# Two-layer trunk of LRU, retention and spatial gating for 512 tokens

A Trainium2 kernel in Tile, and a series of changes to it. Each change is traced through the code, then its result is given.

The kernel keeps the residual stream in `hT`, features on partitions and 512 tokens along the free axis, and runs two layers over it. Weight chunks are fetched in the order of `plan()` through two `raw` slots and split into a high and a low part, so `mm3` forms each product from three matmuls in a PSUM bank. `step` issues one block of matmuls, then due entries of `side`, then up to three background operations from `bg`, then the eviction of the block. Large tiles share slots by tag: `a0` to `a39`, `qk`, `qq` and `qt` have one slot each, while tags of `tp` have one to four. Data dependencies and the release of slots order the engines; a normalised, transposed `hT` goes to `out` at the end.

## The inputs

The reference program's inputs, by name, type and shape:

~~~text
x: float32 [1, 512, 1024]
p: float32 [2, 1, 512, 256]
positions: int32 [1, 512]
mix_norm: float32 [2, 1024]
w_in: float32 [2, 1024, 6144]
lru_conv_w: float32 [2, 4, 768]
lru_conv_b: float32 [2, 768]
lru_w_a: float32 [2, 8, 96, 96]
lru_b_a: float32 [2, 768]
lru_w_x: float32 [2, 8, 96, 96]
lru_b_x: float32 [2, 768]
lru_lambda: float32 [2, 768]
ret_norm: float32 [2, 768]
sgu_ln_g: float32 [2, 512]
sgu_ln_b: float32 [2, 512]
sgu_w_s: float32 [2, 4, 128, 128]
sgu_b_s: float32 [2, 4, 128]
w_out: float32 [2, 2048, 1024]
ple_norm: float32 [2, 1024]
w_ple_gate: float32 [2, 1024, 1024]
w_ple_proj: float32 [2, 256, 1024]
final_norm: float32 [1024]
~~~

## The kernel

This version passes the check below.

~~~python
from collections import deque
from contextlib import ExitStack
import numpy as np
import concourse.bass as bass
import concourse.tile as tile
from concourse import mybir
from concourse._compat import with_exitstack
F32 = mybir.dt.float32
F32R = mybir.dt.float32r
I32 = mybir.dt.int32
AF = mybir.ActivationFunctionType
ALU = mybir.AluOpType
P = 128
DM, S, DEPTH = 1024, 512, 2
KD = DM // P
NH, DH = 6, 128
D_LRU, D_RET, D_SGU = 768, 768, 512
RET_DECAY = 1.0 - 2.0 ** (-5.0 - np.arange(6))
CHUNK_DECAY = [float(x) for x in RET_DECAY**128]
OFF = {"xl": 0, "gl": 768, "q": 1536, "k": 2304, "v": 3072, "gr": 3840, "u": 4608, "vs": 5120, "gs": 5632}
EPS = 1e-6
LB, NB = 96, 8
LRU_AT = {0: 0, 1: 1, 3: 2}
LRU_GROUPS = [(0, 1, 2), (3, 4, 5), (6, 7)]
RSQRT_MAGIC = 1597463007.0
ROUND = 12582912.0
V_MIX, V_PLE, V_FIN, V_CW, V_CB, V_BA, V_BX, V_LAM, V_RN = 0, 16, 32, 40, 88, 100, 116, 132, 148
V_LG, V_LB, NVEC = 160, 168, 176
LOOK = 4
WARM = 11
def plan():
    out = []
    for l in range(DEPTH):
        out += [(l, "in", OFF["xl"] + P * f, 1024) for f in range(6)]
        for c in range(2):
            out += [(l, "inv", (OFF["vs"] + 256 * c, kh), 1024) for kh in range(2)]
        for c in range(4):
            if c in LRU_AT:
                out += [(l, "lg", LRU_AT[c], 2 * LB * len(LRU_GROUPS[LRU_AT[c]]))]
            out += [(l, "in", OFF["u"] + P * c, 1024), (l, "in", OFF["gs"] + P * c, 1024)]
        for h in range(NH):
            if h % 2 == 0:
                out += [(l, "inv", (OFF["v"] + P * h, kh), 1024) for kh in range(2)]
            if h == 0:
                out += [(l, "osg", f, 1024) for f in range(4)]
            out += [(l, "in", OFF[n] + P * h, 1024) for n in ("k", "q", "gr")]
        out += [(l, "in", OFF["gl"] + P * f, 1024) for f in range(6)]
        for f in range(0, 8, 2):
            out += [(l, "oret", f, 768), (l, "oret", f + 1, 768), (l, "olru", f, 768), (l, "olru", f + 1, 768)]
        out += [(l, "p", 0, 1024)]
        for f in range(8):
            out += [(l, "gate", P * f, 1024)]
            if f % 4 == 0:
                out += [(l, "pp", f // 4, 1024)]
    return out
def rows(chunk):
    return LB if chunk[1] == "lg" else P
SLOTS = [
    {"y": range(0, 16), "xc": list(range(16, 28)) + list(range(36, 40)), "lru": range(16, 28), "sgu": range(28, 36), "ret": range(28, 40), "p": range(32, 36)},
    {"y": range(16, 32), "xc": range(0, 16), "lru": range(0, 12), "sgu": range(32, 40), "ret": list(range(32, 40)) + list(range(12, 16)), "p": range(0, 4)},
    {"y": range(0, 0)},
]
@with_exitstack
def trunk(ctx, tc, a):
    nc = tc.nc
    cp = ctx.enter_context(tc.tile_pool(name="cp", bufs=1))
    wp = ctx.enter_context(tc.tile_pool(name="wp", bufs=4))
    tp = ctx.enter_context(tc.tile_pool(name="tp", bufs=2))
    ps = ctx.enter_context(tc.tile_pool(name="ps", bufs=4, space=bass.MemoryType.PSUM))
    V, SC, G, T = nc.vector, nc.scalar, nc.gpsimd, nc.tensor
    def f32(t):
        return t.bitcast(F32)
    def act_tiles(slots, name):
        t = [cp.tile([P, S], F32R, tag=f"a{s}", name=f"{name}{i}") for i, s in enumerate(slots)]
        return list(zip(t[0::2], t[1::2]))
    chunks = plan()
    offs = np.concatenate([[0], np.cumsum([rows(c) * c[3] for c in chunks])])
    st = {"raw": 0, "cv": 0, "use": 0}
    raws, ready = {}, {}
    def halves(i, n):
        return [slice(0, n // 2), slice(n // 2, n)] if i < 2 else [slice(0, n)]
    def emit_raw():
        i = st["raw"]
        n, m = chunks[i][3], rows(chunks[i])
        r = wp.tile([P, 1024], F32, tag="raw", name=f"raw{i}", bufs=2)
        src = a["wall"][int(offs[i]) : int(offs[i + 1])].rearrange("(p c) -> p c", p=m)
        for c in halves(i, n):
            nc.sync.dma_start(out=r[:m, c], in_=src[:, c])
        raws[i] = r
        st["raw"] += 1
    def emit_cv():
        i = st["cv"]
        l, kind, _, n = chunks[i]
        r = raws.pop(i)
        if kind == "p":
            x = act_tiles(SLOTS[l]["p"], f"p{l}_")
            for k in range(2):
                SC.copy(x[k][0], r[:, S * k : S * k + S])
                V.tensor_sub(x[k][1], r[:, S * k : S * k + S], f32(x[k][0]))
            ready[i] = x
        else:
            hi = wp.tile([P, 1024], F32R, tag="whi", name=f"whi{i}")
            lo = wp.tile([P, 1024], F32R, tag="wlo", name=f"wlo{i}")
            m = rows(chunks[i])
            for c in halves(i, n):
                if i < 2:
                    V.tensor_copy(hi[:m, c], r[:m, c])
                else:
                    SC.copy(hi[:m, c], r[:m, c])
                V.tensor_sub(lo[:m, c], r[:m, c], f32(hi[:m, c]))
            ready[i] = (hi, lo)
        st["cv"] += 1
    def prefetch(upto):
        while st["cv"] < min(upto, len(chunks)):
            while st["raw"] < min(st["cv"] + 2, len(chunks)):
                emit_raw()
            emit_cv()
    def take(l, kind, idx):
        i = st["use"]
        assert chunks[i][:3] == (l, kind, idx), (chunks[i], l, kind, idx)
        prefetch(i + 1)
        st["use"] += 1
        return ready.pop(i)
    bg = deque()
    side = []
    def step(pe, evict=None, look=LOOK, n_bg=3, pre=None):
        prefetch(st["use"] + look)
        pe()
        for e in side:
            e[0] -= 1
        while side and side[0][0] <= 0:
            side.pop(0)[1]()
        for _ in range(min(n_bg, len(bg))):
            bg.popleft()()
        if pre:
            pre()
        if evict:
            evict()
    def drain():
        while bg:
            bg.popleft()()
    def mm3(out, wh, wl, xh, xl, first, last):
        T.matmul(out, wh, xh, start=first, stop=False)
        T.matmul(out, wh, xl, start=False, stop=False)
        T.matmul(out, wl, xh, start=False, stop=last)
    def bank(tag="mm", bufs=4, shape=(P, S), name="acc"):
        return ps.tile(list(shape), F32, tag=tag, name=name, bufs=bufs)
    cst = cp.tile([P, 4], F32, name="cst")
    V.memset(cst[:, 0:1], float(np.float32(np.pi / 2)))
    V.memset(cst[:, 1:2], 1e-34)
    SC.activation(cst[:, 2:3], cst[:, 0:1], AF.Square)
    vec = cp.tile([P, NVEC], F32, name="vec")
    nc.scalar.dma_start(out=vec, in_=a["vecs"])
    hT = cp.tile([P, KD, S], F32, name="hT")
    for d in range(KD):
        nc.sync.dma_start(out=hT[:, d, :], in_=a["xT"][:, d, :])
        if d < 2:
            emit_raw()
    spt = tp.tile([P, S], F32, tag="r0", name="spt", bufs=3)
    lam, *sp_tmp = [spt[:, 2 * NB * i : 2 * NB * i + 2 * NB] for i in range(5)]
    nc.sync.dma_start(out=lam, in_=a["vecs"][:, V_LAM : V_LAM + 2 * NB])
    ident = cp.tile([P, P], F32, name="ident")
    nc.sync.dma_start(out=ident, in_=a["ident"])
    inv = cp.tile([P, 2], F32, name="inv")
    nc.sync.dma_start(out=inv, in_=a["rope_c"])
    retc = cp.tile([P, 3 * NH], F32, name="retc")
    nc.sync.dma_start(out=retc, in_=a["ret_c"])
    posi = tp.tile([P, S], I32, tag="m2", name="posi")
    nc.sync.dma_start(out=posi, in_=a["positions"].partition_broadcast(P))
    ones = cp.tile([P, P], F32, name="ones")
    V.memset(ones, 1.0)
    mask = cp.tile([P, P], F32, name="mask")
    G.affine_select(mask, ones, pattern=[[1, P]], compare_op=ALU.is_ge, fill=0.0, base=0, channel_multiplier=-1)
    onesr = cp.tile([P, P], F32R, name="onesr")
    V.tensor_copy(onesr, ones)
    warm = bank("o", 1, name="warm")
    for _ in range(WARM):
        T.matmul(warm[:, :P], ones, ones, start=True, stop=True)
    def ret_c(i, h):
        return retc[:, NH * i + h : NH * i + h + 1]
    def col(base, i):
        return vec[:, base + i : base + i + 1]
    def rsqrt(v, n):
        y = tp.tile([P, n], F32, tag="rs_y", name="rs_y", bufs=4)
        t = tp.tile([P, n], F32, tag="rs_t", name="rs_t", bufs=4)
        V.tensor_scalar(y.bitcast(I32), v.bitcast(I32), -0.5, RSQRT_MAGIC, op0=ALU.mult, op1=ALU.add)
        for _ in range(3):
            V.tensor_mul(t, y, y)
            V.scalar_tensor_tensor(t, t, -0.5, v, op0=ALU.mult, op1=ALU.mult)
            V.scalar_tensor_tensor(y, t, 1.5, y, op0=ALU.add, op1=ALU.mult)
        return y
    nrm = {}
    def norm_tile(d, wbase, x):
        h = hT[:, d, :]
        if x is not None:
            SC.activation(x[d][0], h, AF.Copy, scale=col(wbase, d))
            V.scalar_tensor_tensor(x[d][1], h, col(wbase, d), f32(x[d][0]), op0=ALU.mult, op1=ALU.subtract)
        norm_square(d, slice(0, S))
    def norm_square(d, c):
        n = c.stop - c.start
        sq = tp.tile([P, S], F32, tag="sq", name=f"sq{d}")
        SC.activation(sq[:, :n], hT[:, d, c], AF.Square)
        if d == 0:
            nrm["acc"] = tp.tile([P, S], F32, tag="nacc", name="nacc", bufs=1)
            nrm["sq0"] = sq
        elif d == 1:
            V.tensor_add(nrm["acc"], nrm["sq0"], sq)
        else:
            if n < S and d == KD - 1:
                nrm["last"] = sq
            else:
                (V if d == KD - 1 else G).tensor_add(nrm["acc"][:, c], nrm["acc"][:, c], sq[:, :n])
    def norm_stat(t0=0, nt=4, diag=True):
        v = tp.tile([P, nt], F32, tag="nv", name="nv")
        if diag:
            pst = bank("st", 1, (P, 4), name="nst")
            for t in range(nt):
                T.matmul(pst[:, t : t + 1], nrm["acc"][:, P * (t0 + t) : P * (t0 + t) + P], ones[:, 0:1], start=True, stop=True)
            V.tensor_scalar(v, pst, 1.0 / DM, EPS, op0=ALU.mult, op1=ALU.add)
        else:
            pst = [bank(tag, 1, (P, 1), name="nst" + tag) for tag in ("st", "o")]
            for t in range(nt):
                T.matmul(pst[t], nrm["acc"][:, P * (t0 + t) : P * (t0 + t) + P], ones[:, 0:1], start=True, stop=False)
            for t in range(nt):
                T.matmul(pst[t], nrm["last"][:, P * t : P * t + P], ones[:, 0:1], start=False, stop=True)
            for t in range(nt):
                V.tensor_scalar(v[:, t : t + 1], pst[t], 1.0 / DM, EPS, op0=ALU.mult, op1=ALU.add)
        r = rsqrt(v, nt)
        if not diag:
            return r
        rh = tp.tile([P, 4], F32R, tag="rh", name="rh")
        rl = tp.tile([P, 4], F32R, tag="rl", name="rl")
        V.tensor_copy(rh, r)
        V.tensor_sub(rl, r, f32(rh))
        nrm["dg"] = [tp.tile([P, S], F32R, tag=t, name="n" + t, bufs=b) for t, b in (("dg", 1), ("sq", 2))]
        for x, dg in zip((rh, rl), nrm["dg"]):
            for t in range(4):
                V.tensor_scalar(dg[:, P * t : P * t + P], ident, f32(x)[:, t : t + 1], None, op0=ALU.mult)
        nrm["r"] = r
    def norm_bcast():
        R = bank("st", 1, name="nR")
        T.matmul(R, onesr, nrm["dg"][0], start=True, stop=False)
        T.matmul(R, onesr, nrm["dg"][1], start=False, stop=True)
        nrm["R"] = tp.tile([P, S], F32, tag="R", name="R", bufs=1)
        SC.copy(nrm["R"], R)
        rn = tp.tile([P, 8], F32, tag="rn", name="rn")
        V.tensor_copy(rn[:, 0:4], nrm["r"])
        V.tensor_mul(rn[:, 4:8], nrm["r"], nrm["r"])
        nrm["rn"] = rn
    def feat_steps(l, y, kinds, evicts, look=LOOK, n_bg=3, mid=None):
        accs = []
        def pe():
            ws = [take(l, *k) for k in kinds]
            for _ in kinds:
                accs.append(bank())
            for k in range(KD):
                for acc, (wh, wl) in zip(accs, ws):
                    mm3(acc, wh[:, P * k : P * k + P], wl[:, P * k : P * k + P], *y[k], k == 0, k == KD - 1)
            if mid:
                mid()
        step(pe, lambda: [e(acc) for e, acc in zip(evicts, accs)], look=look, n_bg=n_bg)
    def tok_steps(l, y, off, evict):
        ws = []
        for th in range(2):
            accs = []
            def pe():
                if not ws:
                    ws.extend([take(l, "inv", (off, 0)), take(l, "inv", (off, 1))])
                acc = bank(shape=(P, 2, 256))
                accs.append(acc)
                for j in range(2):
                    t = slice(P * (2 * th + j), P * (2 * th + j) + P)
                    for k in range(KD):
                        wh, wl = ws[k // 4]
                        c = slice(256 * (k % 4), 256 * (k % 4) + 256)
                        mm3(acc[:, j, :], y[k][0][:, t], y[k][1][:, t], wh[:, c], wl[:, c], k == 0, k == KD - 1)
            step(pe, lambda: evict(th, accs[0]), look=LOOK if th == 0 else LOOK - 2)
    def split_to(x, src, e=None):
        SC.copy(x[0], src)
        (e or V).tensor_sub(x[1], src, f32(x[0]))
    def silu_scaled(acc, name):
        x = tp.tile([P, S], F32, tag="sg", name=f"sx{name}", bufs=3)
        V.tensor_mul(x, acc, nrm["R"])
        g = tp.tile([P, S], F32, tag="sgm", name=f"sg{name}", bufs=1)
        SC.activation(g, x, AF.Sigmoid)
        V.tensor_mul(x, x, g)
        return x
    cosT = cp.tile([P, S], F32, name="cosT")
    sinT = cp.tile([P, S], F32, name="sinT")
    def parts(x, bits, n):
        out = []
        for _ in range(n):
            if x == 0.0:
                break
            e = np.floor(np.log2(x))
            q = 2.0 ** (e - bits + 1)
            h = np.floor(x / q) * q
            out.append(float(h))
            x -= h
        return out
    def rope_tables():
        ang = tp.tile([P, S], F32, tag="m2", name="ang")
        n1 = tp.tile([P, S], F32, tag="r0", name="n1", bufs=3)
        n2 = tp.tile([P, S], F32, tag="r1", name="n2", bufs=3)
        big = 2 * np.pi * 2.0**14
        c1 = parts(big, 9, 5)
        c2 = parts(2 * np.pi, 9, 5)
        tmp = cp.tile([P, S], F32, tag="qk", name="angt")
        p2 = float(np.float32(2 * np.pi))
        def red(n, c, out=ang, x=ang):
            return lambda: V.scalar_tensor_tensor(out, n, -c, x, op0=ALU.mult, op1=ALU.add)
        def first():
            V.tensor_copy(ang, posi)
            V.tensor_scalar(ang, ang, inv[:, 0:1], None, op0=ALU.mult)
        def rnd(n, m, x=ang):
            def f():
                V.tensor_scalar(n, x, float(1.0 / m), ROUND, op0=ALU.mult, op1=ALU.add)
                V.tensor_scalar(n, n, -ROUND, None, op0=ALU.add)
            return f
        def last():
            V.tensor_scalar(ang, ang, float(np.float32(3.1415925)), -float(np.float32(3.1415925)), op0=ALU.min, op1=ALU.max)
            SC.activation(sinT, ang, AF.Sin, scale=inv[:, 1:2])
            SC.activation(n1, ang, AF.Abs)
            SC.activation(cosT, n1, AF.Sin, scale=-1.0, bias=cst[:, 0:1])
        ops = [first, rnd(n1, big), red(n1, c1[0]), red(n1, c1[1])]
        ops += [red(n1, c1[2], out=tmp), red(n1, c1[3], out=tmp, x=tmp), rnd(n2, 2 * np.pi, x=tmp), red(n2, c2[0])]
        ops += [red(n1, c1[2]), red(n2, c2[1]), red(n1, c1[3]), red(n2, c2[2]), red(n1, c1[4]), red(n2, c2[3]), red(n2, c2[4])]
        ops += [rnd(n1, 2 * np.pi), red(n1, p2), red(n1, 2 * np.pi - p2), last]
        return ops
    sp4 = cp.tile([P, 2 * NB], F32, name="sp4")
    spm8 = cp.tile([P, 2 * NB], F32, name="spm8")
    def softplus():
        e, d, s, q = sp_tmp
        V.tensor_scalar(d, lam, -1.0, None, op0=ALU.mult)
        V.tensor_tensor(e, lam, d, op=ALU.max)
        SC.activation(e, e, AF.Exp, scale=-1.0)
        V.tensor_scalar(s, e, 2.0, None, op0=ALU.add)
        V.reciprocal(s, s)
        V.tensor_mul(s, s, e)
        V.tensor_mul(q, s, s)
        V.tensor_scalar(e, q, 1.0 / 17, 1.0 / 15, op0=ALU.mult, op1=ALU.add)
        for k in (13, 11, 9, 7, 5, 3, 1):
            V.tensor_mul(e, e, q)
            V.tensor_scalar(e, e, 1.0 / k, None, op0=ALU.add)
        V.tensor_mul(e, e, s)
        V.tensor_scalar(d, d, 0.0, None, op0=ALU.max)
        V.scalar_tensor_tensor(d, e, 2.0, d, op0=ALU.mult, op1=ALU.add)
        V.tensor_scalar(sp4, d, 4.0, None, op0=ALU.mult)
        V.tensor_scalar(spm8, d, -8.0, None, op0=ALU.mult)
    y = act_tiles(SLOTS[0]["y"], "y0_")
    norm_tile(0, V_MIX, y)
    prefetch(1)
    for d in range(1, KD):
        norm_tile(d, V_MIX, y)
    def norm_finish():
        norm_stat()
        norm_bcast()
    for l in range(DEPTH):
        U = cp.tile([LB, NB, S], F32, tag="U", name="U")
        xc = act_tiles(SLOTS[l]["xc"], f"xc{l}_")
        def blocks(c):
            at = P * c
            while at < P * c + P:
                b, r = divmod(at, LB)
                n = min(LB - r, P * c + P - at)
                yield b, r, at - P * c, n
                at += n
        def conv(c):
            def f(acc):
                u = tp.tile([P, S], F32, tag="r1", name=f"xcv{c}", bufs=3)
                xs = tp.tile([P, S], F32, tag="sg", name=f"xs{c}", bufs=3)
                V.tensor_mul(xs, acc, nrm["R"])
                SC.activation(u, xs, AF.Identity, scale=col(V_CW, l * 24 + 18 + c), bias=col(V_CB, l * 6 + c))
                for j in range(1, 4):
                    V.scalar_tensor_tensor(u[:, j:], xs[:, : S - j], col(V_CW, l * 24 + 6 * (3 - j) + c), u[:, j:], op0=ALU.mult, op1=ALU.add)
                for b, r, r0, n in blocks(c):
                    nc.scalar.dma_start(out=U[r : r + n, b, :], in_=u[r0 : r0 + n, :])
                for b in range(NB):
                    if P * c < LB * b + LB <= P * c + P:
                        def sp(b=b):
                            SC.copy(xc[b][0][:LB], U[:, b, :])
                            V.tensor_sub(xc[b][1][:LB], U[:, b, :], f32(xc[b][0])[:LB])
                        bg.append(sp)
            return f
        feat_steps(l, y, [("in", 0), ("in", P)], [conv(0), conv(1)], mid=norm_finish)
        for c in range(2, 6):
            feat_steps(l, y, [("in", P * c)], [conv(c)])
            if l == 0 and c == 2:
                softplus()
                bg.extend(rope_tables())
        rn = nrm["rn"]
        bs = cp.tile([P, 512], F32, tag="qk", name="bs")
        ws = cp.tile([P, 4, P], F32, tag="qq", name="ws")
        bt = cp.tile([P, 512], F32, tag="qt", name="bt")
        nc.sync.dma_start(out=bs, in_=a["sgu_b_s"][l].partition_broadcast(P))
        nc.sync.dma_start(out=ws, in_=a["wsT"][l])
        G.affine_select(ws, ws, pattern=[[0, 4], [1, P]], compare_op=ALU.is_ge, fill=0.0, base=0, channel_multiplier=-1)
        vs = [tp.tile([P, 4, 256], F32, tag="v4", name=f"vs{c}") for c in range(2)]
        bst = tp.tile([P, 4, 2, 6], F32, tag="bst", name="bst", bufs=1)
        mv = tp.tile([P, 4, 2], F32, tag="mv", name="mv", bufs=1)
        def vs_evict(c):
            def f(th, acc):
                SC.copy(vs[c][:, 2 * th : 2 * th + 2, :], acc)
                def stats():
                    for j in range(2):
                        V.bn_stats(bst[:, 2 * th + j, c, :], vs[c][:, 2 * th + j, :])
                bg.append(stats)
            return f
        def ln_apply():
            for t in range(4):
                V.bn_aggr(mv[:, t, :], bst[:, t, :, :])
            vv = tp.tile([P, 4], F32, tag="nv", name="lnv")
            V.tensor_mul(vv, mv[:, :, 1], rn[:, 4:8])
            V.tensor_scalar(vv, vv, EPS, None, op0=ALU.add)
            r = rsqrt(vv, 4)
            V.tensor_mul(r, r, rn[:, 0:4])
            for c in range(2):
                for t in range(4):
                    V.tensor_scalar(vs[c][:, t, :], vs[c][:, t, :], mv[:, t, 0:1], r[:, t : t + 1], op0=ALU.subtract, op1=ALU.mult)
        def bias_rows():
            rs = bank("o", 1, name="rs")
            T.matmul(rs, ones, ws.rearrange("p a b -> p (a b)"), start=True, stop=True)
            for c in range(4):
                g = slice(P * c, P * c + P)
                V.scalar_tensor_tensor(bt[:, g], rs[:, g], col(V_LB, 4 * l + c), bs[:, g], op0=ALU.mult, op1=ALU.add)
        def lru_group(g):
            rts, Ts, sTs, wsg = {}, {}, {}, []
            grp = LRU_GROUPS[g]
            def gate_step(gate, b):
                accs = []
                def pe():
                    if not wsg:
                        wsg.extend(take(l, "lg", g))
                    acc = (bank("sc", 2) if gate else bank())[:LB]
                    accs.append(acc)
                    c = LB * (gate * len(grp) + b - grp[0])
                    mm3(acc, wsg[0][:LB, c : c + LB], wsg[1][:LB, c : c + LB], xc[b][0][:LB], xc[b][1][:LB], True, True)
                def ev():
                    t = tp.tile([P, S], F32, tag=f"r{gate}", name=f"rg{gate}{b}", bufs=3)[:LB]
                    SC.activation(t, accs[0], AF.Sigmoid, bias=col(V_BA if gate == 0 else V_BX, l * NB + b)[:LB])
                    if gate == 0:
                        rts[b] = t
                    else:
                        V.tensor_mul(U[:, b, :], U[:, b, :], t)
                step(pe, ev, look=LOOK if (gate == 0 and b == grp[0]) else LOOK - 1, n_bg=1)
            for b in grp:
                for gate in range(2):
                    gate_step(gate, b)
            def tanh_exp():
                for b in grp:
                    Ts[b] = tp.tile([P, S], F32, tag="r1", name=f"lT{b}", bufs=3)[:LB]
                    SC.activation(Ts[b], rts[b], AF.Tanh, scale=sp4[:LB, l * NB + b : l * NB + b + 1])
                for b in grp:
                    SC.activation(rts[b], rts[b], AF.Exp, scale=spm8[:LB, l * NB + b : l * NB + b + 1])
            def sqrts():
                for o, b in enumerate(grp):
                    sTs[b] = tp.tile([P, S], F32, tag="sq" if o < 2 else "dg", name=f"sT{b}", bufs=2 if o < 2 else 1)[:LB]
                    SC.activation(sTs[b], Ts[b], AF.Sqrt, bias=cst[:LB, 1:2])
            def recur(b):
                def f():
                    u, A = U[:, b, :], rts[b]
                    V.scalar_tensor_tensor(A, A, 1.0, Ts[b], op0=ALU.add, op1=ALU.mult)
                    V.tensor_scalar(A, A, -1.0, 1.0, op0=ALU.mult, op1=ALU.add)
                    V.scalar_tensor_tensor(Ts[b], A, 1.0, sTs[b], op0=ALU.add, op1=ALU.mult)
                    V.tensor_mul(u, u, Ts[b])
                    V.tensor_tensor_scan(u, A, u, 0.0, op0=ALU.mult, op1=ALU.add)
                return f
            bg.extend([tanh_exp, sqrts] + [recur(b) for b in grp])
        for c in range(2):
            tok_steps(l, y, OFF["vs"] + 256 * c, vs_evict(c))
        bg.append(ln_apply)
        drain()
        bias_rows()
        sm = act_tiles(SLOTS[l]["sgu"], f"sm{l}_")
        for c in range(4):
            hold = {}
            def mix():
                mx = bank("o", 1, (P, 4, P), name="mx")
                for n in range(4):
                    T.matmul(mx[:, n, :], vs[c // 2][:, n, P * (c % 2) : P * (c % 2) + P], ws[:, c, :], start=True, stop=True)
                m1 = tp.tile([P, 4, P], F32, tag="nacc", name=f"m1_{c}", bufs=1)
                b = bt[:, P * c : P * c + P].unsqueeze(1).to_broadcast([P, 4, P])
                V.scalar_tensor_tensor(m1, mx, col(V_LG, 4 * l + c), b, op0=ALU.mult, op1=ALU.add)
                m1 = m1.rearrange("p a b -> p (a b)")
                V.tensor_mul(m1, m1, nrm["R"])
                hold["m1"] = m1
            def u_ev(acc):
                hold["m2"] = tp.tile([P, S], F32, tag="m2", name=f"m2_{c}")
                V.tensor_mul(hold["m2"], hold["m1"], acc)
            def g_ev(acc):
                sg = silu_scaled(acc, f"s{c}")
                m2 = hold["m2"]
                def fin(c=c):
                    V.tensor_mul(m2, m2, sg)
                    split_to(sm[c], m2)
                bg.append(fin)
            if c in LRU_AT:
                drain()
                lru_group(LRU_AT[c])
            feat_steps(l, y, [("in", OFF["u"] + P * c)], [u_ev], mid=mix)
            feat_steps(l, y, [("in", OFF["gs"] + P * c)], [g_ev])
        def sgu_out():
            for f in range(4):
                accs = []
                def pe():
                    wh, wl = take(l, "osg", f)
                    for j in range(2):
                        acc = bank()
                        accs.append(acc)
                        for k in range(4):
                            c = slice(256 * k + P * j, 256 * k + P * j + P)
                            mm3(acc, wh[:, c], wl[:, c], *sm[k], k == 0, k == 3)
                def ev():
                    for j in range(2):
                        d = 2 * f + j
                        V.tensor_add(hT[:, d, :], hT[:, d, :], accs[j])
                step(pe, ev)
        rm = None
        v4 = None
        for h in range(NH):
            if h % 2 == 0:
                v4 = tp.tile([P, 4, 256], F32, tag="v4", name=f"v{h}")
                tok_steps(l, y, OFF["v"] + P * h, lambda th, acc: SC.copy(v4[:, 2 * th : 2 * th + 2, :], acc))
            if h == 0:
                drain()
                sgu_out()
                rm = act_tiles(SLOTS[l]["ret"], f"rm{l}_")
            hd = {}
            def rope_ev(nm):
                def f(acc):
                    t = cp.tile([P, S], F32, tag="qt", name=f"rt{nm}{h}")
                    o = cp.tile([P, S], F32, tag="q" + nm, name=f"{nm}{h}")
                    V.tensor_mul(t[0:64, :], acc[64:128, :], sinT[64:128, :])
                    V.tensor_mul(t[64:128, :], acc[0:64, :], sinT[0:64, :])
                    V.tensor_mul(o, acc, cosT)
                    V.tensor_add(o, o, t)
                    hd[nm] = o
                return f
            def g_ev(acc):
                hd["sg"] = silu_scaled(acc, f"r{h}")
            feat_steps(l, y, [("in", OFF["k"] + P * h)], [rope_ev("k")])
            feat_steps(l, y, [("in", OFF["q"] + P * h)], [rope_ev("q")])
            def scores(h=h, hd=hd):
                k, q = hd["k"], hd["q"]
                kf = tp.tile([P, 8], F32, tag="kf", name=f"kf{h}")
                V.tensor_scalar(kf[:, 0:4], rn[:, 4:8], ret_c(0, h), None, op0=ALU.mult)
                V.tensor_scalar(kf[:, 4:8], rn[:, 4:8], ret_c(1, h), None, op0=ALU.mult)
                b = bank("sc", 2, (P, 4, P), name="sc")
                t = bank("sc", 2, (P, 4, P), name="kt")
                s = tp.tile([P, 4, P], F32, tag="r1", name=f"s{h}", bufs=3)
                kn = tp.tile([P, 4, P], F32, tag="r0", name=f"kn{h}", bufs=3)
                for n in range(3):
                    T.transpose(t[:, n, :], k[:, P * n : P * n + P], ident)
                for n in range(4):
                    c = slice(P * n, P * n + P)
                    T.matmul(b[:, n, :], k[:, c], q[:, c], start=True, stop=True)
                for n in range(3):
                    SC.activation(kn[:, n, :], t[:, n, :], AF.Copy, scale=kf[:, 4 + n : 5 + n])
                for n in range(4):
                    V.scalar_tensor_tensor(s[:, n, :], b[:, n, :], kf[:, n : n + 1], mask, op0=ALU.mult, op1=ALU.mult)
                hd["s"], hd["kn"] = s, kn
            def states(h=h, hd=hd, v4=v4):
                e = slice(P * (h % 2), P * (h % 2) + P)
                kv = bank("st", 1, (P, 4, P), name="kv")
                st_ = tp.tile([P, 4, P], F32, tag="r1", name=f"st{h}", bufs=3)
                for n in range(3):
                    T.matmul(kv[:, n, :], hd["kn"][:, n, :], v4[:, n, e], start=True, stop=True)
                for n in range(3):
                    if n == 0:
                        V.tensor_copy(st_[:, 0, :], kv[:, 0, :])
                    else:
                        V.scalar_tensor_tensor(st_[:, n, :], st_[:, n - 1, :], CHUNK_DECAY[h], kv[:, n, :], op0=ALU.mult, op1=ALU.add)
                hd["st"] = st_
            def omm(h=h, hd=hd, v4=v4):
                o = bank("o", 1, name="o")
                e = slice(P * (h % 2), P * (h % 2) + P)
                for n in range(4):
                    c = slice(P * n, P * n + P)
                    T.matmul(o[:, c], hd["s"][:, n, :], v4[:, n, e], start=True, stop=n == 0)
                    if n:
                        T.matmul(o[:, c], hd["q"][:, c], hd["st"][:, n - 1, :], start=False, stop=True)
                of = tp.tile([P, 8], F32, tag="of", name=f"of{h}")
                V.tensor_scalar(of[:, 0:4], rn[:, 0:4], ret_c(2, h), None, op0=ALU.mult)
                V.tensor_mul(of[:, 4:8], of[:, 0:4], of[:, 0:4])
                oq = cp.tile([P, 4, P], F32, tag="qt", name="oq")
                SC.activation(oq.rearrange("p a b -> p (a b)"), o, AF.Square)
                v = tp.tile([P, 4], F32, tag="nv", name="ov")
                V.reduce_sum(v, oq, axis=mybir.AxisListType.X)
                V.scalar_tensor_tensor(v, v, 1.0 / DH, of[:, 4:8], op0=ALU.mult, op1=ALU.mult)
                V.tensor_scalar(v, v, EPS, None, op0=ALU.add)
                r = rsqrt(v, 4)
                V.tensor_mul(r, r, of[:, 0:4])
                ob = tp.tile([P, S], F32, tag="sq", name="ob")
                for t in range(4):
                    SC.activation(ob[:, P * t : P * t + P], o[:, P * t : P * t + P], AF.Copy, scale=r[:, t : t + 1])
                hd["ob"] = ob
            def otr(h=h, hd=hd):
                oT = bank("o", 1, name="oT")
                for t in range(4):
                    c = slice(P * t, P * t + P)
                    T.transpose(oT[:, c], hd["ob"][:, c], ident)
                m = tp.tile([P, S], F32, tag="m2", name=f"rm{h}")
                V.scalar_tensor_tensor(m, oT, col(V_RN, l * 6 + h), hd["sg"], op0=ALU.mult, op1=ALU.mult)
                split_to(rm[h], m)
            feat_steps(l, y, [("in", OFF["gr"] + P * h)], [g_ev])
            side.extend([[1, scores], [2, states], [3, omm], [5, otr]])
            side.sort(key=lambda e: e[0])
        ml = act_tiles(SLOTS[l]["lru"], f"ml{l}_")
        for c in range(6):
            hc = tp.tile([P, S], F32, tag="r0", name=f"hc{c}", bufs=3)
            for b, r, r0, n in blocks(c):
                nc.scalar.dma_start(out=hc[r0 : r0 + n, :], in_=U[r : r + n, b, :])
            def gl_ev(acc):
                sg = silu_scaled(acc, f"l{c}")
                V.tensor_mul(hc, hc, sg)
                split_to(ml[c], hc)
            feat_steps(l, y, [("in", OFF["gl"] + P * c)], [gl_ev])
        z = act_tiles(SLOTS[l]["y"], f"z{l}_")
        for f in range(0, 8, 2):
            accs = {}
            for kind, x, first in (("oret", rm, True), ("olru", ml, False)):
                for j in range(2):
                    def pe():
                        wh, wl = take(l, kind, f + j)
                        if first:
                            accs[j] = bank()
                        for k in range(6):
                            c = slice(P * k, P * k + P)
                            mm3(accs[j], wh[:, c], wl[:, c], *x[k], first and k == 0, not first and k == 5)
                    def ev():
                        if not first:
                            d = f + j
                            V.tensor_add(hT[:, d, :], hT[:, d, :], accs[j])
                            norm_tile(d, V_PLE + 8 * l, z)
                    step(pe, ev)
        last = l == DEPTH - 1
        y = None if last else act_tiles(SLOTS[l + 1]["y"], f"y{l + 1}_")
        x = take(l, "p", 0)
        wpp = None
        tails = [(f, slice(0, S)) for f in range(KD)]
        if last:
            tails = tails[:6] + [(f, slice(256 * c, 256 * c + 256)) for c in range(2) for f in (6, 7)]
        wg, fins = {}, []
        for f, tk in tails:
            n = tk.stop - tk.start
            accs = []
            def pe(f=f, tk=tk, n=n, accs=accs):
                nonlocal wpp
                if f not in wg:
                    wg[f] = take(l, "gate", P * f)
                if f % 4 == 0:
                    wpp = take(l, "pp", f // 4)
                acc, b = bank(), bank("sc", 2, name=f"pp{f}")
                accs.extend([acc[:, :n], b[:, :n]])
                wh, wl = wg[f]
                for k in range(KD):
                    c = slice(P * k, P * k + P)
                    mm3(acc[:, :n], wh[:, c], wl[:, c], z[k][0][:, tk], z[k][1][:, tk], k == 0, k == KD - 1)
                for k in range(2):
                    c = slice(S * k + P * (f % 4), S * k + P * (f % 4) + P)
                    mm3(b[:, :n], wpp[0][:, c], wpp[1][:, c], x[k][0][:, tk], x[k][1][:, tk], k == 0, k == 1)
                if f == 1:
                    norm_finish()
            def ev(f=f, tk=tk, n=n, accs=accs):
                g = tp.tile([P, S], F32, tag="sg", name=f"pg_{f}", bufs=3)[:, :n]
                h = hT[:, f, tk]
                V.tensor_mul(g, accs[0], nrm["R"][:, tk])
                SC.activation(g, g, AF.Sigmoid)
                V.tensor_mul(g, g, accs[1])
                V.tensor_add(h, h, g)
                if last:
                    norm_square(f, tk)
                    SC.activation(h, h, AF.Copy, scale=col(V_FIN, f))
                else:
                    norm_tile(f, V_MIX + 8 * (l + 1), y)
            if f == 0:
                first_ev = ev
            step(pe, None if f == 0 else ev, pre=first_ev if f == 1 else None)
            if last and f == KD - 1:
                fins.append((tk.start // P, norm_stat(tk.start // P, 2, False)))
    for t0, r in fins:
        for t in range(2):
            tok = slice(P * (t0 + t), P * (t0 + t) + P)
            for half in range(2):
                acc = bank()
                for d in range(4):
                    T.transpose(acc[:, P * d : P * d + P], hT[:, 4 * half + d, tok], ident)
                o = cp.tile([P, S], F32, tag=f"a{32 + 2 * (t0 + t) + half}", name=f"o{t0}{t}{half}")
                if half == 0 or t0 == 0:
                    SC.activation(o, acc, AF.Copy, scale=r[:, t : t + 1])
                else:
                    V.tensor_scalar(o, acc, r[:, t : t + 1], None, op0=ALU.mult)
                nc.sync.dma_start(out=a["out"][tok, S * half : S * half + S], in_=o)
def layout(inp):
    f = np.float32
    w_in, w_out = inp["w_in"], inp["w_out"]
    p = np.ascontiguousarray(inp["p"][:, 0].transpose(0, 2, 1)).reshape(DEPTH, 2, P, S)
    def kt(w, r0, n, f0, nf):
        return w[r0 : r0 + n * P, f0 : f0 + nf].reshape(n, P, nf).transpose(1, 0, 2)
    arrs = []
    for l, kind, idx, n in plan():
        if kind == "p":
            x = p[l].transpose(1, 0, 2)
        elif kind == "pp":
            x = kt(inp["w_ple_proj"][l], 0, 2, 512 * idx, 512)
        elif kind == "in":
            x = kt(w_in[l], 0, 8, idx, P)
        elif kind == "inv":
            x = kt(w_in[l], 512 * idx[1], 4, idx[0], 256)
        elif kind == "lg":
            b = LRU_GROUPS[idx]
            x = np.concatenate([inp[w][l, b[0] : b[-1] + 1].transpose(1, 0, 2).reshape(LB, -1) for w in ("lru_w_a", "lru_w_x")], 1)
        elif kind == "osg":
            x = kt(w_out[l], 1536, 4, 256 * idx, 256)
        elif kind == "oret":
            x = kt(w_out[l], 768, 6, P * idx, P)
        elif kind == "olru":
            x = kt(w_out[l], 0, 6, P * idx, P)
        else:
            x = kt(inp["w_ple_gate"][l], 0, 8, idx, P)
        assert x.size == rows((l, kind)) * n
        arrs.append(x.reshape(-1))
    def cols(v):
        return v.reshape(-1, P).T
    def cols96(v):
        return np.concatenate([v.reshape(-1, LB).T, np.zeros((P - LB, v.size // LB), f)])
    vecs = np.concatenate([(cols96 if k in ("lru_b_a", "lru_b_x", "lru_lambda") else cols)(inp[k]) for k in ("mix_norm", "ple_norm", "final_norm", "lru_conv_w", "lru_conv_b", "lru_b_a", "lru_b_x", "lru_lambda", "ret_norm", "sgu_ln_g", "sgu_ln_b")], 1)
    assert vecs.shape == (P, NVEC)
    half = DH // 2
    invf = (10000.0 ** (-np.arange(half) / half)).astype(f)
    sgn = np.concatenate([np.ones(half, f), -np.ones(half, f)])
    g, at = RET_DECAY[None, :], np.arange(P)[:, None]
    ret_c = np.concatenate([g ** -(at + 1.0) * DH**-0.5, g ** (P - 1.0 - at) * DH**-0.5, g ** (at + 1.0)], 1)
    return {
        "wall": np.concatenate(arrs),
        "xT": np.ascontiguousarray(inp["x"][0].T.reshape(KD, P, S).transpose(1, 0, 2)),
        "vecs": np.ascontiguousarray(vecs),
        "positions": np.ascontiguousarray(inp["positions"][0]),
        "rope_c": np.stack([np.concatenate([invf, invf]), sgn], 1),
        "ident": np.eye(P, dtype=f),
        "ret_c": ret_c.astype(f),
        "sgu_b_s": np.ascontiguousarray(inp["sgu_b_s"].reshape(DEPTH, 512)),
        "wsT": np.ascontiguousarray(inp["sgu_w_s"].transpose(0, 3, 1, 2)),
    }
def kernel(**inputs):
    import concourse.bacc as _bacc
    from concourse.bass_utils import run_bass_kernel_spmd as _run
    nc = _bacc.Bacc("TRN2", target_bir_lowering=False, num_devices=1)
    arrays = layout({k: np.asarray(v) for k, v in inputs.items()})
    aps = {n: nc.dram_tensor(f"in_{n}", x.shape, mybir.dt.from_np(x.dtype), kind="ExternalInput").ap() for n, x in arrays.items()}
    aps["out"] = nc.dram_tensor("out_dram", (S, DM), F32, kind="ExternalOutput").ap()
    with tile.TileContext(nc) as tc:
        trunk(tc, aps)
    r = _run(nc, [{f"in_{n}": x for n, x in arrays.items()}], core_ids=[0])
    return r.results[0]["out_dram"].reshape(1, S, DM)
~~~

## The check

Each version is built for the chip and then run in the instruction-level simulator with its race detector on. The run must end, and the outputs must be finite and agree with the reference within bounds. A version can fail by a data race (a PSUM bank conflict among them), a semaphore race, a deadlock, NaN or inf, wrong values, a read of memory that it has not written, or a refusal by the build. The simulator fills memory that was never written with NaN and refuses most reads of bytes that still belong to an earlier tile. Tile gives a tile its slot at its first write; tiles of one tag take their slots in the order in which the code first writes them, while other ready work may be reordered; a deadlock over slots is found when the kernel is built.

## Change 1, to the kernel above

~~~diff
--- before.py
+++ after.py
@@ -303,18 +303,16 @@
         n1 = tp.tile([P, S], F32, tag="r0", name="n1", bufs=3)
         n2 = tp.tile([P, S], F32, tag="r1", name="n2", bufs=3)
         big = 2 * np.pi * 2.0**14
-        c1 = parts(big, 9, 5)
+        c1 = parts(big, 9, 7)
         c2 = parts(2 * np.pi, 9, 5)
-        tmp = cp.tile([P, S], F32, tag="qk", name="angt")
-        p2 = float(np.float32(2 * np.pi))
-        def red(n, c, out=ang, x=ang):
-            return lambda: V.scalar_tensor_tensor(out, n, -c, x, op0=ALU.mult, op1=ALU.add)
+        def red(n, c):
+            return lambda: V.scalar_tensor_tensor(ang, n, -c, ang, op0=ALU.mult, op1=ALU.add)
         def first():
             V.tensor_copy(ang, posi)
             V.tensor_scalar(ang, ang, inv[:, 0:1], None, op0=ALU.mult)
-        def rnd(n, m, x=ang):
+        def rnd(n, m):
             def f():
-                V.tensor_scalar(n, x, float(1.0 / m), ROUND, op0=ALU.mult, op1=ALU.add)
+                V.tensor_scalar(n, ang, float(1.0 / m), ROUND, op0=ALU.mult, op1=ALU.add)
                 V.tensor_scalar(n, n, -ROUND, None, op0=ALU.add)
             return f
         def last():
@@ -322,10 +320,11 @@
             SC.activation(sinT, ang, AF.Sin, scale=inv[:, 1:2])
             SC.activation(n1, ang, AF.Abs)
             SC.activation(cosT, n1, AF.Sin, scale=-1.0, bias=cst[:, 0:1])
-        ops = [first, rnd(n1, big), red(n1, c1[0]), red(n1, c1[1])]
-        ops += [red(n1, c1[2], out=tmp), red(n1, c1[3], out=tmp, x=tmp), rnd(n2, 2 * np.pi, x=tmp), red(n2, c2[0])]
-        ops += [red(n1, c1[2]), red(n2, c2[1]), red(n1, c1[3]), red(n2, c2[2]), red(n1, c1[4]), red(n2, c2[3]), red(n2, c2[4])]
-        ops += [rnd(n1, 2 * np.pi), red(n1, p2), red(n1, 2 * np.pi - p2), last]
+        low = [red(n1, c) for c in c1[2:]], [red(n2, c) for c in c2[1:]]
+        ops = [first, rnd(n1, big), red(n1, c1[0]), red(n1, c1[1]), rnd(n2, 2 * np.pi), red(n2, c2[0])]
+        for i in range(max(len(low[0]), len(low[1]))):
+            ops += [x[i] for x in low if i < len(x)]
+        ops.append(last)
         return ops
     sp4 = cp.tile([P, 2 * NB], F32, name="sp4")
     spm8 = cp.tile([P, 2 * NB], F32, name="spm8")
@@ -385,7 +384,7 @@
         feat_steps(l, y, [("in", 0), ("in", P)], [conv(0), conv(1)], mid=norm_finish)
         for c in range(2, 6):
             feat_steps(l, y, [("in", P * c)], [conv(c)])
-            if l == 0 and c == 2:
+            if l == 0 and c == 3:
                 softplus()
                 bg.extend(rope_tables())
         rn = nrm["rn"]
@@ -670,7 +669,6 @@
                 V.tensor_add(h, h, g)
                 if last:
                     norm_square(f, tk)
-                    SC.activation(h, h, AF.Copy, scale=col(V_FIN, f))
                 else:
                     norm_tile(f, V_MIX + 8 * (l + 1), y)
             if f == 0:
@@ -678,19 +676,22 @@
             step(pe, None if f == 0 else ev, pre=first_ev if f == 1 else None)
             if last and f == KD - 1:
                 fins.append((tk.start // P, norm_stat(tk.start // P, 2, False)))
+    wd = [cp.tile([P, 4, P], F32, tag=t, name=f"wd{t}") for t in ("qk", "qq")]
+    for d in range(KD):
+        V.tensor_scalar(wd[d // 4][:, d % 4, :], ident, col(V_FIN, d), None, op0=ALU.mult)
     for t0, r in fins:
         for t in range(2):
             tok = slice(P * (t0 + t), P * (t0 + t) + P)
             for half in range(2):
                 acc = bank()
                 for d in range(4):
-                    T.transpose(acc[:, P * d : P * d + P], hT[:, 4 * half + d, tok], ident)
+                    T.matmul(acc[:, P * d : P * d + P], hT[:, 4 * half + d, tok], wd[half][:, d, :], start=True, stop=True)
                 o = cp.tile([P, S], F32, tag=f"a{32 + 2 * (t0 + t) + half}", name=f"o{t0}{t}{half}")
                 if half == 0 or t0 == 0:
                     SC.activation(o, acc, AF.Copy, scale=r[:, t : t + 1])
                 else:
                     V.tensor_scalar(o, acc, r[:, t : t + 1], None, op0=ALU.mult)
-                nc.sync.dma_start(out=a["out"][tok, S * half : S * half + S], in_=o)
+                (nc.sync if half == 0 else nc.scalar).dma_start(out=a["out"][tok, S * half : S * half + S], in_=o)
 def layout(inp):
     f = np.float32
     w_in, w_out = inp["w_in"], inp["w_out"]
@@ -727,7 +728,7 @@
     vecs = np.concatenate([(cols96 if k in ("lru_b_a", "lru_b_x", "lru_lambda") else cols)(inp[k]) for k in ("mix_norm", "ple_norm", "final_norm", "lru_conv_w", "lru_conv_b", "lru_b_a", "lru_b_x", "lru_lambda", "ret_norm", "sgu_ln_g", "sgu_ln_b")], 1)
     assert vecs.shape == (P, NVEC)
     half = DH // 2
-    invf = (10000.0 ** (-np.arange(half) / half)).astype(f)
+    invf = (f(10000.0) ** (-np.arange(half, dtype=f) / f(half))).astype(f)
     sgn = np.concatenate([np.ones(half, f), -np.ones(half, f)])
     g, at = RET_DECAY[None, :], np.arange(P)[:, None]
     ret_c = np.concatenate([g ** -(at + 1.0) * DH**-0.5, g ** (P - 1.0 - at) * DH**-0.5, g ** (at + 1.0)], 1)
~~~

The rope reduction takes both quotients early, softplus and rope start one column later, final weights move into a diagonal matmul, and output DMAs use two queues. Two things are to be checked: whether `ang` lies within pi at the clamp in `last` although `n2` is rounded before `c1[2:]` is subtracted, and whether `wd` applies each `V_FIN` column once from free `qk` and `qq` slots.

`parts` uses up the 53 bits of `big` in five parts, so `c1` is unchanged: 102912, 31.6875 and a rest, `c1[2:]`, of 0.0206. For angles below `big`/2, about 51,471.9, `n1` is 0, every `red(n1, c)` subtracts zero, `n2` counts whole turns, and the `c2` parts bring `ang` within pi up to the quotient's rounding. Each count of `n1` adds 0.0206 of overshoot: position one million, `n1` = 10, gives 0.21, and the clamp touches one angle in thirty and moves it by at most 0.21, a root mean square of about 0.02 over all angles at the fastest frequency and less at the slower ones. `last` runs in the third of the four `vs` steps, before a head reads `sinT`. `invf` in float32 moves only by the rounding of the power, as the exponents i/64 are exact.

The last `qk` and `qq` tiles before `wd` are head 5's k and q, read last by `scores` and `omm`, which come due in the first and third of the six `gl` steps; both slots are free. `wd[half][:, d, :]` is `ident` times `V_FIN` column `4 * half + d`, the block of features that `hT[:, 4 * half + d, tok]` supplies, and the scaling in `ev` is gone, so each weight counts once. The eight `o` tiles use tags `a32` to `a39`, so the two queues share no buffer.

Verdict: it passes the check.

Result: the version passed the check.

## Change 2, on top of change 1

~~~diff
--- before.py
+++ after.py
@@ -165,7 +165,7 @@
     nc.sync.dma_start(out=inv, in_=a["rope_c"])
     retc = cp.tile([P, 3 * NH], F32, name="retc")
     nc.sync.dma_start(out=retc, in_=a["ret_c"])
-    posi = tp.tile([P, S], I32, tag="m2", name="posi")
+    posi = cp.tile([P, S], I32, tag="qq", name="posi")
     nc.sync.dma_start(out=posi, in_=a["positions"].partition_broadcast(P))
     ones = cp.tile([P, P], F32, name="ones")
     V.memset(ones, 1.0)
@@ -213,10 +213,17 @@
     def norm_stat(t0=0, nt=4, diag=True):
         v = tp.tile([P, nt], F32, tag="nv", name="nv")
         if diag:
-            pst = bank("st", 1, (P, 4), name="nst")
-            for t in range(nt):
-                T.matmul(pst[:, t : t + 1], nrm["acc"][:, P * (t0 + t) : P * (t0 + t) + P], ones[:, 0:1], start=True, stop=True)
-            V.tensor_scalar(v, pst, 1.0 / DM, EPS, op0=ALU.mult, op1=ALU.add)
+            ah = tp.tile([P, S], F32R, tag="m2", name="nacch")
+            al = tp.tile([P, S], F32R, tag="m2", name="naccl")
+            split_to((ah, al), nrm["acc"])
+            pst = bank("st", 1, (P, 4, P), name="nst")
+            sums = pst.rearrange("p a b -> p (a b)")
+            T.matmul(sums, onesr, ah, start=True, stop=False)
+            T.matmul(sums, onesr, al, start=False, stop=True)
+            own = tp.tile([P, 4, P], F32, tag="sq", name="nown")
+            V.tensor_mul(own, pst, ident.unsqueeze(1).to_broadcast([P, 4, P]))
+            V.reduce_sum(v, own, axis=mybir.AxisListType.X)
+            V.tensor_scalar(v, v, 1.0 / DM, EPS, op0=ALU.mult, op1=ALU.add)
         else:
             pst = [bank(tag, 1, (P, 1), name="nst" + tag) for tag in ("st", "o")]
             for t in range(nt):
@@ -299,7 +306,7 @@
             x -= h
         return out
     def rope_tables():
-        ang = tp.tile([P, S], F32, tag="m2", name="ang")
+        ang = cp.tile([P, S], F32, tag="qt", name="ang")
         n1 = tp.tile([P, S], F32, tag="r0", name="n1", bufs=3)
         n2 = tp.tile([P, S], F32, tag="r1", name="n2", bufs=3)
         big = 2 * np.pi * 2.0**14
~~~

The diagonal path of `norm_stat` sums a split accumulator with full-width matmuls and picks out the diagonal, while `posi` and `ang` move to tags `qq` and `qt`. Two things are to be checked: whether `posi` and `ang` have their last reads before `ws` and `bt` need those slots, and whether `own`, reduced over its last axis, gives each token's sum in `v`.

`bg` is first in, first out, and `step` takes three entries before its evict. After column 3 it holds the conversion of block 4 and then the rope list, so column 4's step runs `first`, whose `V.tensor_copy(ang, posi)` reads `posi`. The DMA that writes `ws` into `qq` stands after column 5. `ang` takes `qt` in that same `first` and is last read in `last`, which runs in the third `vs` step, before `bias_rows()` writes `bt`. Each one-slot tag passes on in code order, and the two `m2` slots are free for `ah` and `al`.

`onesr` is all ones, so the two accumulating matmuls leave in every partition p the total of token 128a + b at `pst[p, a, b]`; its 512 fp32 values fill one bank. Multiplying by the broadcast `ident` keeps b = p, and the sum over the last axis gives `v[p, a]` the total of token 128a + p. That is the layout which `dg[:, P * t : P * t + P]` uses with `rh[:, t]`. `al` carries the remainder of `ah`, so the sum keeps its precision.

Verdict: it passes the check.

Result: the version passed the check.

## Change 3, to the kernel above

~~~diff
--- before.py
+++ after.py
@@ -322,10 +322,11 @@
             SC.activation(sinT, ang, AF.Sin, scale=inv[:, 1:2])
             SC.activation(n1, ang, AF.Abs)
             SC.activation(cosT, n1, AF.Sin, scale=-1.0, bias=cst[:, 0:1])
-        ops = [first, rnd(n1, big), red(n1, c1[0]), red(n1, c1[1])]
-        ops += [red(n1, c1[2], out=tmp), red(n1, c1[3], out=tmp, x=tmp), rnd(n2, 2 * np.pi, x=tmp), red(n2, c2[0])]
-        ops += [red(n1, c1[2]), red(n2, c2[1]), red(n1, c1[3]), red(n2, c2[2]), red(n1, c1[4]), red(n2, c2[3]), red(n2, c2[4])]
-        ops += [rnd(n1, 2 * np.pi), red(n1, p2), red(n1, 2 * np.pi - p2), last]
+        low = [red(n1, c) for c in c1[2:]], [red(n2, c) for c in c2[1:]]
+        ops = [first, rnd(n1, big), red(n1, c1[0]), red(n1, c1[1]), rnd(n2, 2 * np.pi), red(n2, c2[0])]
+        for i in range(max(len(low[0]), len(low[1]))):
+            ops += [x[i] for x in low if i < len(x)]
+        ops.append(last)
         return ops
     sp4 = cp.tile([P, 2 * NB], F32, name="sp4")
     spm8 = cp.tile([P, 2 * NB], F32, name="spm8")
~~~

The list of rope reduction steps is rebuilt: `n2` is rounded from `ang` directly, the low parts are interleaved, and the closing reduction by `p2` is dropped. Two things are to be checked: whether `ang` lies within pi at the clamp in `last` with `n2` taken before `c1[2:]` is subtracted, and whether nothing reads `tmp`, which no step now writes.

`big` is 102943.708, and `parts` yields 102912 and 31.6875 first, so `c1[2:]` sums to 0.0206. `n1` is the nearest integer to `ang`/`big`. For an angle below 51,471 it is 0, each `red(n1, c)` adds an exact zero, and `n2` is the nearest number of turns of `ang` itself. The five `c2` parts have at most 9 bits each and sum to 2π, so their products with `n2` are exact and leave `ang` within pi up to the quotient's rounding, which the `min` and `max` in `last` cut off. Above that, each count of `n1` adds 0.0206 of overshoot; position one million, with `n1` = 10, reaches 0.21, and the clamp touches one angle in thirty and moves it by at most 0.21, a root mean square of about 0.02 over all angles at the fastest frequency and less at the slower ones.

`red` and `rnd` keep the defaults `out=ang` and `x=ang`, and all thirteen operations before `last` are built without those arguments, so they read and write `ang`, `n1` and `n2`. A tile takes its slot at its first write, so `angt` takes none and `bs` finds the single `qk` slot free.

Verdict: it passes the check.

Result: the version passed the check.

## Change 4, on top of change 2

~~~diff
--- before.py
+++ after.py
@@ -165,7 +165,7 @@
     nc.sync.dma_start(out=inv, in_=a["rope_c"])
     retc = cp.tile([P, 3 * NH], F32, name="retc")
     nc.sync.dma_start(out=retc, in_=a["ret_c"])
-    posi = cp.tile([P, S], I32, tag="qq", name="posi")
+    posi = tp.tile([P, S], I32, tag="m2", name="posi")
     nc.sync.dma_start(out=posi, in_=a["positions"].partition_broadcast(P))
     ones = cp.tile([P, P], F32, name="ones")
     V.memset(ones, 1.0)
@@ -306,7 +306,7 @@
             x -= h
         return out
     def rope_tables():
-        ang = cp.tile([P, S], F32, tag="qt", name="ang")
+        ang = tp.tile([P, S], F32, tag="m2", name="ang")
         n1 = tp.tile([P, S], F32, tag="r0", name="n1", bufs=3)
         n2 = tp.tile([P, S], F32, tag="r1", name="n2", bufs=3)
         big = 2 * np.pi * 2.0**14
~~~

The tiles `posi` and `ang` move back to the two-slot tag `m2`, which the split accumulator in `norm_stat` also uses. Two things are to be checked: whether `al` can get an `m2` slot at its first write while `ah` and `posi` still have readers to come, and whether `ang` can get one in `first` while `posi` is being read.

Tag `m2` of pool `tp` has two slots, and its tiles are first written in the order `posi`, `ah`, `al`, `ang`. The DMA gives `posi` one slot; its reader is `V.tensor_copy(ang, posi)` in `first`. In `norm_stat`, `split_to` gives `ah` the other by `SC.copy(x[0], src)`. The first write of `al` is `V.tensor_sub(x[1], src, f32(x[0]))`, and both slots are held. That instruction itself reads `ah`, so `ah` cannot be released before `al` is written. `posi` is released only by the copy into `ang`, which follows `al` in the order of the tag and needs a slot too. So `al` waits for `ah` or `posi`, `ah` for `al`, `posi` for `ang`, and `ang` for `al`.

In `first` alone, `posi` and `ang` would fill two of two slots, but that point is never reached.

Without `al` the sums are incomplete and `nrm["R"]` is never written. The accumulators of columns 0 to 3 wait for it in all four `mm` banks, column 4 finds none, and the weight prefetch stalls behind it. The build finds a deadlock.

Verdict: it deadlocks.

Result: the version deadlocked.

~~~text
DeadlockException: Deadlock detected!
Tile naccl_271 (needed by I-273, InstTensorTensor from kernel.py::287) is waiting for a slot of tag 'm2' of pool 'tp' (bufs=2); all of that tag's slots are held by nacch_270, posi_96.
Tile acc_463 (needed by I-464, InstMatmult from kernel.py::143) is waiting for a slot of tag 'mm' of pool 'ps' (bufs=4); all of that tag's slots are held by acc_219, acc_220, acc_345, acc_389.
Tile whi8_505 (needed by I-507, InstTensorCopy from kernel.py::109) is waiting for a slot of tag 'whi' of pool 'wp' (bufs=4); all of that tag's slots are held by whi4_335, whi5_341, whi6_385, whi7_459.
Tile raw10_557 (needed by I-558, InstDMACopy from kernel.py::88) is waiting for a slot of tag 'raw' of pool 'wp' (bufs=2); all of that tag's slots are held by raw8_457, raw9_503.
[cut]
~~~
